# A change to a kernel

A Trainium2 kernel in raw Bass. Each change is traced through the code before it is run; then its result is given, and at the end why.

## The inputs

From the reference program:

~~~python
D_MODEL = 1024
BATCH = 1
SEQ = 512
DEPTH = 2
GRID_W = 64
D_GROUP = 256
N_GROUPS = 4
D_MIX = N_GROUPS * D_GROUP
HEAD_DIM = 64
CONV_A_WIDTH = 31
CONV_B_WIDTH = 3
SWA_Q_HEADS = D_GROUP // HEAD_DIM
SWA_KV_HEADS = 2
SWA_WINDOW = 128
SWA_BLOCK = 128
NA_HEADS = D_GROUP // HEAD_DIM
NA_KH_MAX = 8
NA_KW = 16
ROPE_THETA = 10000.0
EPS = 1e-6
NEG_INF = -1e30
SPLIT_SIZES = (
    D_GROUP, D_GROUP, D_GROUP,
    D_GROUP, D_GROUP, D_GROUP, D_GROUP,
    SWA_Q_HEADS * HEAD_DIM, SWA_KV_HEADS * HEAD_DIM,
    SWA_KV_HEADS * HEAD_DIM, D_GROUP,
    NA_HEADS * HEAD_DIM, NA_HEADS * HEAD_DIM,
    NA_HEADS * HEAD_DIM, D_GROUP,
)
D_IN = sum(SPLIT_SIZES)
POOL_GROUPS = 4
POOL_GROUP_DIM = D_MODEL // 16
POOL_WIDTH = POOL_GROUPS * POOL_GROUP_DIM
POOL_WINDOWS = (2, 4, 8, 16)
MLA_HEADS = 8
MLA_NOPE_DIM = D_MODEL // 16
MLA_ROPE_DIM = D_MODEL // 32
MLA_V_DIM = D_MODEL // 16
MLA_Q_RANK = 3 * D_MODEL // 8
MLA_KV_RANK = D_MODEL // 4
Q_BLOCK = 128
LRU_HEADS = 4
def setup_inputs(seed=0):
    out = dict(first_inputs(seed))
    for name, value in second_inputs(seed + 1).items():
        if name != "x":
            out[name + "_2"] = value
    return out
def setup_inputs(seed=0):
    import zlib
    import numpy as np
    out = dict(_drawn_inputs(seed))
    spreads = {}
    factors = {'conv_a_b': 4.096,
     'ln_a_g': 3.239,
     'ln_a_b': 8.0,
     'swa_sink': 8.0,
     'na_rpb': 8.0,
     'g_q_2': 8.0,
     'g_kv_2': 6.788,
     'b_lru_a_2': 48.336,
     'b_lru_x_2': 23.309,
     'b_gate_2': 8.0}
    for name, (base, spread) in spreads.items():
        noise = np.random.default_rng([zlib.crc32(name.encode()), seed]).standard_normal(out[name].shape)
        drawn = base * np.exp(spread * noise) if base else spread * noise
        out[name] = __import__('jax').numpy.asarray(drawn.astype(out[name].dtype))
    for name, factor in factors.items():
        out[name] = (out[name] * factor).astype(out[name].dtype)
    return out
~~~

## The kernel

This version passes the check below. Parts that the changes do not touch are left out, as marked.

~~~python
from contextlib import ExitStack
import numpy as np
import concourse.bass as bass
from concourse import mybir
F32 = mybir.dt.float32
F32R = mybir.dt.float32r
ALU = mybir.AluOpType
ACT = mybir.ActivationFunctionType
P = 128
S = 512
D = 1024
KT = D // P
DEPTH = 2
EPS = 1e-6
# ... lines 15 to 17 left out
CONV_A = 31
PAD_A = CONV_A // 2
POOLPAD = 16
# ... lines 21 to 25 left out
for _k, _w in (("conv_a_w", 2 * CONV_A), ("conv_a_b", 2), ("ln_g", 2), ("ln_b", 2),
# ... lines 27 to 39 left out
class Count:
    def __init__(self, sem, start, segments):
        self.sem, self.start, self.at_, off = sem, start, {}, 0
        for seg, reps, names in segments:
            for k, name in enumerate(names):
                assert (seg, name) not in self.at_, name
                self.at_[seg, name] = (off + k + 1, len(names))
            off += reps * len(names)
        self.total = off
        COUNTS.append(self)
    def at(self, l, name, seg="", i=0):
        k, step = self.at_[seg, name]
        return l * self.total + i * step + (self.start + k)
    def end(self):
        return self.start + DEPTH * self.total
class Own:
    def __init__(self, sem):
        self.sem, self.base, self.n, self.recent, self.outer = sem, 0, 0, [], []
    def step(self):
        self.n += 1
        self.recent.append((self.sem, self.base + self.n))
        return 1
    def reach(self, sem, value):
        self.recent.append((sem, value))
        return 1
    def event(self, count, l, name, seg="", i=0):
        return self.reach(count.sem, count.at(l, name, seg, i))
    def last(self, behind=0):
        return self.recent[max(0, len(self.recent) - 1 - behind)]
    def enter(self, i, per):
        self.outer.append((self.base, self.n, per))
        self.base, self.n = self.base + self.n + i * per, 0
        self.recent = 3 * [(self.sem, self.base)]
    def leave(self, times):
        base, n, per = self.outer.pop()
        assert self.n == per, f"the body counts {self.n}, not {per}"
        self.base, self.n = base, n + times * per
        self.recent = 3 * [(self.sem, self.base + self.n)]
B1_UNITS = ["a0", "a1", "dq", "dk", "dv", "dz", "bc", "bx", "bb", "cq", "ck", "cz", "bz", "az", "o0", "o1", "o2", "o3"]
B1_CHUNKS = [n for u in B1_UNITS for n in (("av" + u[1], "au" + u[1]) if u in ("a0", "a1") else (u + "0", u + "1"))]
# ... lines 80 to 86 stand in the diff
DVE_STEPS_H = 49
DVE_STEPS_M = 7
DVE_STEPS_F = 9
STEPS = 8
# ... lines 91 to 98 stand in the diff
        if i == STEPS:
            out += ["cq0", "cq1", "ck0", "ck1", "cv"]
        if i == 1:
            out.append("dv1")
        out += [f"pt{i}a"] if i < STEPS else [f"pt{i}a", f"pt{i}b"]
        fill = FILL.get(i, "")
        if i == LN_STEP + 4:
            out.append("y" + FILL[i - 1])
        if fill[:2] in ("bz", "az") and i != LN_STEP + 3:
            out.append("y" + fill)
        out.append(f"y{i}")
    return out
def filled(name):
    return [i for i, n in FILL.items() if n == name][0]
def head_names(jj):
    out = [f"k{jj}0", f"k{jj}1", f"q{jj}0", f"v{jj}"]
    for s in range(4):
        out += [f"pt{jj}{s}{b}" for b in ("ab" if s % 2 else "a")]
        if s == 0:
            out.append(f"q{jj}1")
        out.append(f"y{jj}{s}")
    return out
def build(nc, dram):
    COUNTS.clear()
    with ExitStack() as ctx:
        _build(nc, dram, ctx)
def _build(nc, dram, ctx):
    def sem(name):
        return ctx.enter_context(nc.semaphore(name))
    def sb(name, shape, dt=F32, where=ctx):
        return where.enter_context(nc.sbuf_tensor(name, shape, dt))
    def two(name, shape, where=ctx):
        return (sb(name + "_hi", shape, F32R, where), sb(name + "_lo", shape, F32R, where))
    X = sb("X", [P, KT, S])
# ... lines 133 to 135 left out
    W = two("W", [P, 2, 2048])
    PRE = sb("PRE", [P, 2, S])
    TMP = sb("TMP", [P, 2, S])
    ident = sb("ident", [P, P])
    ones = sb("ones", [P, P])
    PR = sb("PR", [P, 2, S])
    SM = sb("SM", [P, 16])
    NR = sb("NR", [P, 8])
    MEAN = sb("MEAN", [P, 8])
    EPA = sb("EPA", [P, 4])
    GX = sb("GX", [P, 2 * KT])
    SPARES = sb("SPARES", [P, 4])
    spare, spare_a, spare_v, EPSC = (SPARES[:, n:n + 1] for n in range(4))
    PARF = sb("PARF", [P, 6 * KT])
    banks = [ctx.enter_context(nc.psum_tensor(f"bank{i}", [P, S], F32)) for i in range(8)]
    G, SC, TB, OB, NB = banks[0:2], banks[2:4], banks[4:6], banks[6], banks[7]
    w_raw = [sem("w_raw0"), sem("w_raw1")]
    w_hi = sem("w_hi")
    w_lo = sem("w_lo")
    consts_in = sem("consts_in")
    gains_in = sem("gains_in")
    x_in = [sem(f"x_in{k}") for k in range(4)]
    start = sem("start")
    par_in = sem("par_in")
    bias_in = [sem("bias_in0"), sem("bias_in1")]
    rope_in = sem("rope_in")
    x_out = sem("x_out")
    ln_in, ln_out, ls_ready = sem("ln_in"), sem("ln_out"), sem("ls_ready")
    ls_abs, ls_exp = sem("ls_abs"), sem("ls_exp")
    act_step, dve_step, pool_step = sem("act_step"), sem("dve_step"), sem("pool_step")
    class Block:
        pass
    b1 = Block()
    b1.done = Count(sem("proj_done1"), 1, [("", 1, B1_CHUNKS)])
    split_names = b1_splits()
    b1.hi = Count(sem("split_hi1"), 0, [("", 1, split_names)])
    b1.lo = Count(sem("split_lo1"), 0, [("", 1, split_names)])
    b1.pre = Count(sem("pre1"), 0, [("", 1, [n for n in split_names if n[0] in "my"
# ... lines 174 to 181 stand in the diff
    b1.ex = Count(sem("exp1"), 0, [("", 1, steps)])
    b1.pn = Count(sem("probs1"), 0, [("", 1, steps)])
    b1.tr = Count(sem("transposed1"), 0, [("", 1, steps)])
    b1.pv = Count(sem("attended1"), 1, [("", 1, steps)])
    norms1 = ["n", "mean", "var"]
    b1.acc = Count(sem("norm_acc1"), 0, [("", 1, norms1)])
    b1.ss = Count(sem("norm_sum1"), 0, [("", 1, norms1)])
    b1.ms = Count(sem("norm_mean1"), 0, [("", 1, ["n"])])
    b1.rt = Count(sem("norm_root1"), 0, [("", 1, ["n", "var"])])
    b1.dg = Count(sem("norm_diag1"), 0, [("", 1, ["n", "var"])])
    b1.bc = Count(sem("norm_spread1"), 0, [("", 1, ["n", "var"])])
    b1.vt = Count(sem("values_rows1"), 0, [("", 1, ["0", "1"])])
    b1.vd = Count(sem("values_done1"), 0, [("", 1, ["0", "1"])])
    b1.layer = Count(sem("layer1"), 1, [("", 1, ["end"])])
    b2 = Block()
    lats = ["kv0", "kv1", "q00", "q01", "q2", "kr"]
    pair_chunks = [f"{n}{jj}{s}" for jj in range(2) for n, s in
                   (("k", 0), ("q", 0), ("q", 1), ("v", 0), ("g", 0), ("g", 1), ("g", 2), ("g", 3))]
    gates = ["t0", "t1"]
    outs = [f"o{m}" for m in range(KT)]
    ups, downs = [f"u{m}" for m in range(KT)], [f"d{m}" for m in range(KT)]
    pools = ["lr0", "lr1", "pl0", "pl1"]
    b2.done = Count(sem("proj_done2"), 1, [("", 1, lats), ("h", 2, pair_chunks), ("mid", 1, pools + gates),
                                            ("m", 3, gates), ("out", 1, outs), ("f0", 1, ups),
                                            ("f", 3, downs + ups), ("f3", 1, downs)])
    mid = ["uc0", "uc1", "pm0", "pm1", "lh0", "lh1", "py0", "py1"]
    norm_tiles = [f"n{k}" for k in range(KT)]
    sp = [("", 1, norm_tiles + ["l0", "l3", "l4", "l1", "l2", "kr"]),
          ("h", 2, head_names(0) + head_names(1)), ("mid", 1, mid),
          ("m", 3, ["b0", "b1"]), ("m3", 1, ["b0", "b1"]),
          ("n2", 1, [f"e{k}" for k in range(KT)]), ("f0", 1, ups), ("f", 3, ups)]
    b2.hi = Count(sem("split_hi2"), 0, sp)
    b2.lo = Count(sem("split_lo2"), 0, sp)
    qnames = [f"q{jj}{a}" for jj in range(2) for a in range(2)]
    b2.pre = Count(sem("pre2"), 0, [("", 1, ["l3", "l4", "kr"]), ("h", 2, qnames), ("mid", 1, mid),
# ... lines 217 to 223 left out
    b2.aux = Count(sem("act_aux2"), 2, [("h", 2, [c for c in pair_chunks if c[0] == "g"]),
# ... lines 225 to 239 left out
    b2.acc = Count(sem("norm_acc2"), 0, [("", 1, norms2)])
# ... lines 241 to 251 left out
    with m1:
# ... lines 253 to 263 left out
        CA = t1("CA", [P, 2, S])
        CBX = t1("CBX", [P, 2 * S + P])
        CB = CBX[:, 0:2 * S].rearrange("p (a n) -> p a n", a=2)
        VT = CBX[:, :].rearrange("p (a n) -> p a n", a=2)
        CX = t1("CX", [P, 2, S + 2])
# ... lines 269 to 271 left out
    with m2:
# ... lines 273 to 292 left out
        with m2b:
            UP = t2("UP", [P, 2, S + POOLPAD], F32, m2b)
# ... lines 295 to 324 left out
    def _(pool):
# ... lines 326 to 335 left out
        with pool.Fori(0, UNITS // 2) as i:
            for s in range(2):
                pool.wait_ge(w_hi, 2 * i + s + 1)
                for kt in range(KT):
                    part = slice(256 * kt, 256 * kt + 256)
                    ins = nc.gpsimd.tensor_tensor(W[1][:, s, part], W_raw[:, s, part],
                                                  W[0][:, s, part].bitcast(F32), ALU.subtract)
                ins.then_inc(w_lo, 1)
# ... lines 344 to 352 left out
    def tiles(src):
        return lambda p, k: src[p][:, k, :]
    def chunk_pairs(s, c, src, kts=range(KT), at=0):
        return [([w_tile(p, s, at + k, c * P, P) for p in range(2)],
                 [src[p][:, kt, :] for p in range(2)]) for k, kt in enumerate(kts)]
    def token_major(pe, out, s, c, src, kts=range(KT), at=0):
        for t in range(4):
            mm = three(pe, out[:, t * P:(t + 1) * P],
                       [([src(p, kt)[:, t * P:(t + 1) * P] for p in range(2)],
# ... lines 362 to 364 left out
    def by_tiles(pe, slot, src, ready, between={}, out=G):
        last = [None, None]
        for kt in range(KT):
# ... lines 368 to 370 left out
            for c in range(2):
                for a, b in ((0, 0), (0, 1), (1, 0)):
                    last[c] = pe.matmul(out[c][:, :], w_tile(a, slot, kt, c * P, P), src[b][:, kt, :],
# ... lines 374 to 376 left out
    def pe_norm(pe, b, l, name, acc):
        pe_sums(pe, b, l, name, (acc,))
        pe_spread(pe, b, l, name)
    def pe_sums(pe, b, l, name, accs, ready=None):
        count, at = ready or (b.acc, l)
        pe.wait_ge(count.sem, count.at(at, name))
        for n, acc in enumerate(accs):
            for t in range(4):
                mm = pe.matmul(NB[:, 4 * n + t:4 * n + t + 1], acc[:, t * P:(t + 1) * P], ones[:, 0:1],
                               start=True, stop=True, skip_group_check=True)
        mm.then_inc(b.ss.sem, 1)
    def pe_spread(pe, b, l, name, diagonal=TMP[:, 0, :], bank=NB):
# ... lines 389 to 400 left out
    def pe_attend(pe, reach, values, probs):
# ... lines 402 to 404 left out
        for k, (n, qs) in enumerate(blocks):
            lo, hi = qs[0] * P, (qs[-1] + 1) * P
            for a, b in ((0, 0), (0, 1), (1, 0)):
                mm = pe.matmul(OB[:, lo:hi], values(a, n), probs[b][:, n, lo:hi], start=(k == 0 and a == 0 and b == 0),
                               stop=(k == len(blocks) - 1 and a == 1), skip_group_check=True)
        return mm
    def b1_bank(name):
        kind = TB if name in ("av1", "au1", "dv0", "dv1") else SC if name[:2] == "dq" else G
# ... lines 413 to 442 left out
    def _(pe):
# ... lines 444 to 447 left out
        for l in range(DEPTH):
            RAW, NORMED = operands(l)
            def free_bank(n):
                if n < 2:
                    pe.wait_ge(b1.free.sem, b1.free.at(l, "av0") - 1)
                    return
                name = {"dk0": "av0", "dk1": "au0", "dv0": "av1", "dv1": "au1", "dz0": "dk0",
                        "dz1": "dk1"}.get(B1_CHUNKS[n], B1_CHUNKS[n - 2])
                if B1_CHUNKS[n] in ("av1", "au1", "dq0", "dq1"):
# ... lines 457 to 459 left out
                else:
                    reader = b1.aux if ("", name) in b1.aux.at_ else b1.lo
                    pe.wait_ge(reader.sem, reader.at(l, "cv" if name == "ck1" else name))
            def chunk(name):
# ... lines 464 to 478 left out
                else:
                    mm = three(pe, out[:, :], chunk_pairs(k % 2, c, RAW if name in ("av1", "au1") else NORMED))
# ... lines 481 to 495 left out
            def values(c):
# ... lines 497 to 499 left out
                for t in range(4):
                    mm = pe.transpose(NB[:, t * P:(t + 1) * P], VT[:, c, HD + t * P:HD + (t + 1) * P], ident[:, :])
# ... lines 502 to 513 left out
            def attend(i):
# ... lines 515 to 521 left out
                if i < STEPS:
                    pair = i // 4
                    for k, (tile, r0, r1, slot, w) in enumerate(near_tiles(i)):
                        to = (slot - (1 if slot else 0)) // 2 * P if w == 1 else 0
                        for a, b in ((0, 0), (0, 1), (1, 0)):
                            mm = pe.matmul(OB[:, to:to + w * P], AV[a][r0:r1, tile, pair * P:(pair + 1) * P],
# ... lines 528 to 539 left out
            if l:
                chunk("av1")
# ... lines 542 to 558 left out
            for i in range(2 * STEPS):
                if i == 1:
                    values(1)
                if i == STEPS:
# ... lines 563 to 565 left out
                    chunk("cz0")
# ... lines 567 to 571 left out
                if i == LN_STEP + 3:
                    pe_spread(pe, b1, l, "var")
                if i == LN_STEP + 1:
                    pe.wait_ge(b1.acc.sem, b1.acc.at(l, "mean"))
                    for c in range(2):
                        mm = pe.matmul(NB[:, :], ones[:, :], CA[:, c, :], start=(c == 0), stop=(c == 1))
                    mm.then_inc(b1.ss.sem, 1)
                if i == LN_STEP + 2:
# ... lines 580 to 587 left out
        for l in range(DEPTH):
# ... lines 589 to 593 left out
            for mm in by_tiles(pe, 0, H, lambda kt: pe.wait_ge(b2.lo.sem, b2.lo.at(l, f"n{kt}")),
                               {2: lambda: pe_sums(pe, b2, l, "n", (ACC2,) if l else (ACC2, ACCG)),
                                6: lambda: pe_spread(pe, b2, l, "n", bank=OB)}):
# ... lines 597 to 613 left out
            for j in range(2):
                pe.wait_ge(b2.lo.sem, b2.lo.at(l, "l2"))
                for jj in range(2):
# ... lines 617 to 635 left out
                    token_major(pe, NB, slot, 1, lat, (3, 4), 3).then_inc(b2.done.sem, 1)
# ... lines 637 to 690 left out
            def small(name, src, operand, out):
                pe.wait_ge(b2.lo.sem, b2.lo.at(l, src, "mid"))
# ... lines 693 to 700 left out
            for c in range(2):
                small(f"a{c}", f"uc{c}", 6 + c, TB[c])
                small(f"x{c}", f"uc{c}", 6 + c, (OB, NB)[c])
# ... lines 704 to 710 left out
            def branches(seg, i):
                for c in range(2):
                    pe.wait_ge(b2.brf.sem, b2.brf.at(l, str(c), seg, i) - 2)
                    pe.wait_ge(b2.aux.sem, b2.aux.at(l, "rx1", "mid"))
                    pool_, mla, lru = ((SC[0], TB[0], SC[1]), (TB[1], OB, NB))[c]
# ... lines 716 to 728 left out
            pe.wait_ge(b2.lo.sem, b2.lo.at(l, "b1", "m", 2))
# ... lines 730 to 732 left out
            pe.wait_ge(b2.lo.sem, b2.lo.at(l, "b1", "m3"))
# ... lines 734 to 741 left out
            def up(first, seg, i, bank_read):
                for n in range(KT):
# ... lines 744 to 747 left out
                    else:
                        pe.wait_ge(b2.aux.sem, b2.aux.at(l, f"u{n - 2}", seg, i))
# ... lines 750 to 758 left out
            def down(first, seg, i, last_up):
                for n in range(KT):
                    if n % 2 == 0:
                        pe.wait_ge(w_lo, first + n // 2 + 3)
                    if n < 2:
                        pe.wait_ge(b2.aux.sem, last_up(b2.aux, 6 + n))
# ... lines 765 to 782 left out
        pe_sums(pe, bf, 0, "n", (ACC2,), (b2.acc, DEPTH))
        pe_spread(pe, bf, 0, "n", bank=OB)
    @block.scalar
    def _(act):
        own = Own(act_step)
        def load(dst, src, sem_):
            act.dma_start(dst, src).then_inc(sem_, 16)
# ... lines 790 to 792 left out
        for dst, src in ((ident[:, :], "ident"), (MS[:, :], "window"), (NM[:, :], "columns")):
            load(dst, dram[src], consts_in)
        def prep(b, l, k, after, step=0, back=0):
# ... lines 796 to 810 left out
        def root_of_sums(b, l, name, n):
# ... lines 812 to 815 left out
            nc.scalar.activation(NR[:, 0:4], NB[:, 0:4], ACT.Sqrt, bias=EPSC[:, :], scale=1.0 / n) \
                .then_inc(b.rt.sem, own.event(b.rt, l, name))
        def exps(b, l, name, reach, scale, sink=None, seg="", i=0):
            act.wait_ge(b.red.sem, b.red.at(l, name, seg, i))
            for q in range(2):
# ... lines 821 to 827 left out
                ins = nc.scalar.activation(part, part, ACT.Exp, bias=SM[:, 2 + q:3 + q], scale=scale, accum_out=SM[:, 4 + q:5 + q])
                if q:
                    ins.then_inc(b.ex.sem, own.event(b.ex, l, name, seg, i))
                else:
                    ins.then_inc(act_step, own.step())
# ... lines 833 to 855 left out
        for l in range(DEPTH):
            RAW, NORMED = operands(l)
            def begin(name):
# ... lines 859 to 862 left out
                if k == 1:
                    prep(1, l, 1, (b1.done, l, "av0"), back=1)
                else:
                    prep(1, l, k, (b1.done, l, B1_CHUNKS[2 * k - 3]))
            def chunk(name, begun=False):
# ... lines 868 to 886 left out
                elif kind in ("dz", "cz", "bz", "az"):
                    act.wait_ge(*own.last(1))
                    nc.scalar.activation(TH, bank_[:, :], ACT.Tanh, scale=0.5) \
                        .then_inc(b1.aux.sem, own.event(b1.aux, l, name))
                elif kind == "bc":
                    act.wait_ge(*own.last(1))
                    nc.scalar.activation(CB[:, c, :], bank_[:, :], ACT.Copy) \
                        .then_inc(b1.aux.sem, own.event(b1.aux, l, name))
# ... lines 895 to 909 left out
            begin("av0")
            root(b1, l, "n")
            begin("av1")
# ... lines 913 to 917 left out
            for c in range(2):
                act.wait_ge(b1.free.sem, b1.free.at(l, f"av{c}"))
                act.wait_ge(*own.last(1))
                nc.scalar.activation(CA[:, c, :], CA[:, c, :], ACT.Tanh, scale=0.5) \
                    .then_inc(b1.aux.sem, own.event(b1.aux, l, f"av{c}"))
# ... lines 923 to 934 left out
            def values(c):
                act.wait_ge(b1.vd.sem, b1.vd.at(l, str(c)))
                hi(b1, l, f"dv{c}", AV[0][:, :, c * P:(c + 1) * P], NB[:, :].rearrange("p (t n) -> p t n", t=4))
# ... lines 938 to 940 left out
            for i in range(2 * STEPS):
                if i == STEPS:
# ... lines 943 to 945 left out
                    chunk("cz0")
# ... lines 947 to 957 left out
                if i == LN_STEP + 3:
                    begin(FILL[i])
                if i == LN_STEP + 4:
                    chunk(FILL[i - 1], begun=True)
                if i in FILL and i != LN_STEP + 3:
                    chunk(FILL[i])
                if i == LN_STEP + 2:
# ... lines 965 to 973 left out
                if i == LN_STEP + 3:
                    for c in range(2):
                        act.wait_ge(ln_in, 2 * l + (c + 1))
                        act.wait_ge(*own.last(1))
                        nc.scalar.activation(TMP[:, c, :], CA[:, c, :], ACT.Tanh, scale=0.5) \
                            .then_inc(b1.aux.sem, own.event(b1.aux, l, f"ln{c}"))
# ... lines 980 to 999 left out
        for l in range(DEPTH):
# ... lines 1001 to 1025 left out
            for j in range(2):
                for jj in range(2):
# ... lines 1028 to 1042 left out
                    hi(b2, l, f"v{jj}", V2[0][:, :, :], NB[:, :].rearrange("p (t n) -> p t n", t=4), "h", j)
                    softmax(0)
                    for s in range(4):
# ... lines 1046 to 1063 left out
                        nc.scalar.activation(gate, gate, ACT.Tanh, bias=HB[:, bass.ds(4 * j + (4 + col), 1)],
                                             scale=0.5) \
                            .then_inc(b2.aux.sem, own.event(b2.aux, l, f"g{jj}{s}", "h", j))
# ... lines 1067 to 1069 left out
                        hi(b2, l, f"y{jj}{s}",
                           Y[0][r, bass.ds(2 * j + (2 + jj), 1), half * 256:(half + 1) * 256].rearrange(
                               "p a n -> p (a n)"), OB[r, 0:256], "h", j)
# ... lines 1073 to 1081 left out
            for c in range(2):
                act.wait_ge(b2.sm.sem, b2.sm.at(l, f"a{c}"))
                act.wait_ge(*own.last(1))
                nc.scalar.activation(L[:, c, 1, :], TB[c][:, :], ACT.Tanh, bias=HB[:, c:c + 1], scale=0.5) \
                    .then_inc(b2.aux.sem, own.event(b2.aux, l, f"ra{c}", "mid"))
                act.wait_ge(b2.sm.sem, b2.sm.at(l, f"x{c}"))
                act.wait_ge(*own.last(1))
                nc.scalar.activation(L[:, c, 2, :], (OB, NB)[c][:, :], ACT.Tanh, bias=HB[:, 2 + c:3 + c], scale=0.5) \
                    .then_inc(b2.aux.sem, own.event(b2.aux, l, f"rx{c}", "mid"))
# ... lines 1091 to 1093 left out
                nc.scalar.activation(L[:, c, 3, :], L[:, c, 1, :], ACT.Tanh, bias=LS[:, 12 + c:13 + c],
                                     scale=LS[:, 12 + c:13 + c]) \
                    .then_inc(b2.aux.sem, own.event(b2.aux, l, f"lt{c}", "mid"))
                act.wait_ge(*own.last(1))
                nc.scalar.activation(L[:, c, 4, :], L[:, c, 1, :], ACT.Exp, bias=LS[:, 14 + c:15 + c],
                                     scale=LS[:, 14 + c:15 + c]) \
                    .then_inc(b2.aux.sem, own.event(b2.aux, l, f"la{c}", "mid"))
                act.wait_ge(*own.last(0))
                nc.scalar.activation(L[:, c, 1, :], L[:, c, 4, :], ACT.Square) \
                    .then_inc(b2.aux.sem, own.event(b2.aux, l, f"sq{c}", "mid"))
# ... lines 1104 to 1106 left out
            for c in range(2):
                act.wait_ge(b2.lru.sem, b2.lru.at(l, f"c{c}"))
                act.wait_ge(*own.last(1))
                nc.scalar.activation(L[:, c, 1, :], L[:, c, 3, :], ACT.Sqrt) \
                    .then_inc(b2.aux.sem, own.event(b2.aux, l, f"rt{c}", "mid"))
            def gate_tanh(turn, seg, i, first, chunks=range(2)):
                for c in chunks:
                    act.wait_ge(b2.free.sem, b2.free.at(l, f"t{c}", seg, i))
                    act.wait_ge(*own.last(1))
                    nc.scalar.activation(PR[:, c, :], PR[:, c, :], ACT.Tanh, scale=0.5,
                                         bias=HB[:, bass.ds(turn + (first + c), 1)]) \
                        .then_inc(b2.aux.sem, own.event(b2.aux, l, f"t{c}", seg, i))
# ... lines 1119 to 1151 left out
            def up(k, step, seg, i, before):
                for n in range(KT):
# ... lines 1154 to 1159 left out
                    nc.scalar.activation(TMP[:, n % 2, :], G[n % 2][:, :], ACT.Relu) \
                        .then_inc(b2.aux.sem, own.event(b2.aux, l, f"u{n}", seg, i))
# ... lines 1162 to 1192 left out
    def _(dve):
        own = Own(dve_step)
        def lo(b, l, name, out, in_, hi_, seg="", i=0, half=False, behind=1):
            dve.wait_ge(b.hi.sem, b.hi.at(l, name, seg, i))
            dve.wait_ge(*own.last(behind))
            if half:
                ins = nc.vector.scalar_tensor_tensor(out, in_, 0.5, hi_.bitcast(F32), ALU.mult, ALU.subtract)
            else:
                ins = nc.vector.tensor_tensor(out, in_, hi_.bitcast(F32), ALU.subtract)
            ins.then_inc(b.lo.sem, own.event(b.lo, l, name, seg, i))
# ... lines 1203 to 1212 left out
        def diagonal(b, l, name, out, col):
            for t in range(4):
                dve.wait_ge(*own.last(1 if t else 0))
                ins = nc.vector.tensor_scalar(out[:, t * P:(t + 1) * P], ident[:, :], NR[:, col + t:col + t + 1],
                                              None, ALU.mult)
                if t == 3:
                    ins.then_inc(b.dg.sem, own.event(b.dg, l, name))
                else:
                    ins.then_inc(dve_step, own.step())
# ... lines 1222 to 1260 left out
        def mean(b, l, name, n=D, eps=None):
            dve.wait_ge(b.ss.sem, b.ss.at(l, name))
            dve.wait_ge(*own.last(1))
            if eps is None:
                ins = nc.vector.tensor_scalar(MEAN[:, 0:4], NB[:, 0:4], 1.0 / n, EPS, ALU.mult, ALU.add)
            else:
                ins = nc.vector.scalar_tensor_tensor(MEAN[:, 0:4], NB[:, 0:4], 1.0 / n, eps, ALU.mult, ALU.add)
            ins.then_inc(b.ms.sem, own.event(b.ms, l, name))
        def spread_scale(b, l, name):
            dve.wait_ge(b.ss.sem, b.ss.at(l, name))
            dve.wait_ge(*own.last(1))
            nc.vector.tensor_scalar(NR[:, 0:4], NB[:, 0:4], 1.0 / D, EPS, ALU.mult, ALU.add).then_inc(dve_step, own.step())
            dve.wait_ge(*own.last(0))
            nc.vector.reciprocal(NR[:, 0:4], NR[:, 0:4]).then_inc(dve_step, own.step())
            for t in range(4):
                dve.wait_ge(*own.last(1 if t else 0))
                ins = nc.vector.tensor_scalar(PR[:, 1, t * P:(t + 1) * P], ident[:, :], NR[:, t:t + 1], None, ALU.mult)
                if t == 3:
                    ins.then_inc(b.dg.sem, own.event(b.dg, l, name))
                else:
                    ins.then_inc(dve_step, own.step())
# ... lines 1282 to 1286 left out
        def squares(acc, src, first, ready=None):
            dve.wait_ge(*own.last(0))
            nc.vector.tensor_tensor(acc if first else PRE[:, 1, :], src, src, ALU.mult).then_inc(dve_step, own.step())
            if not first:
                dve.wait_ge(*own.last(0))
                ins = nc.vector.tensor_tensor(acc, acc, PRE[:, 1, :], ALU.add)
                if ready:
                    ins.then_inc(ready[0].sem, own.event(ready[0], ready[1], "n"))
                else:
                    ins.then_inc(dve_step, own.step())
# ... lines 1297 to 1312 left out
        def normalise(b, l, name, reach, sink, seg="", i=0):
# ... lines 1314 to 1318 left out
            nc.vector.reciprocal(SM[:, 6:8], SM[:, 4:6]).then_inc(dve_step, own.step())
            for q in range(2):
                dve.wait_ge(*own.last(q))
                part = PR[:, q, reach[q][0]:reach[q][1]]
                ins = nc.vector.tensor_scalar(part, part, SM[:, 6 + q:7 + q], None, ALU.mult)
                if q:
                    ins.then_inc(b.pn.sem, own.event(b.pn, l, name, seg, i))
                else:
                    ins.then_inc(dve_step, own.step())
        for tile in (HA, CX, PR):
            nc.vector.memset(tile[:, :, :], 0.0).then_inc(dve_step, own.step())
        dve.wait_ge(start, 1)
        dve.wait_ge(gains_in, 16)
        between, mix = (PARF[:, g:g + KT] for g in (GAINS["between"], GAINS["b2"][0]))
        dve.wait_ge(*own.last(1))
        nc.vector.tensor_tensor(GX[:, 0:KT], between, mix, ALU.mult).then_inc(dve_step, own.step())
        dve.wait_ge(*own.last(1))
        nc.vector.tensor_tensor(GX[:, KT:2 * KT], between, between, ALU.mult).then_inc(dve_step, own.step())
        for k in range(KT):
            if k % 2 == 0:
                dve.wait_ge(x_in[k // 2], 16)
            squares(ACC1[:, :], X[:, k, :], k == 0, (b1.acc, 0) if k == KT - 1 else None)
            norm_lo(b1, 0, k, PARF[:, k:k + 1])
        dve.wait_ge(consts_in, 16 * N_CONST)
        for l in range(DEPTH):
            dve.wait_ge(par_in, 16 * l + 16)
            dve.wait_ge(*own.last(1))
            nc.vector.tensor_scalar(PAR1[:, P1["conv_a_w"]:P1["conv_a_w"] + 2 * CONV_A], PAR1[:,
                                    P1["conv_a_w"]:P1["conv_a_w"] + 2 * CONV_A], 0.5, None, ALU.mult) \
                .then_inc(dve_step, own.step())
            RAW, NORMED = operands(l)
            mean(b1, l, "n")
            diagonals(b1, l, "n")
            dve.wait_ge(*own.last(1))
# ... lines 1353 to 1371 stand in the diff
                    if half == 0:
                        dve.wait_ge(bias_in[h % 2], 32 * l + 16 * (h // 2 + 1))
                        dve.wait_ge(*own.last(1))
                        nc.vector.scalar_tensor_tensor(BT[:, h % 2, :], BT[:, h % 2, :], 8.0, NM[:, :], ALU.mult,
                                                       ALU.add).then_inc(dve_step, own.step())
                    masks = [BT[:, h % 2, a:b] for a, b in (((0, 192), (192, 448)), ((192, 448), (448, 640)))[half]]
                    row_max(b1, l, str(i), b1_columns(i), masks, 0.125, 1.0)
                else:
                    masks = []
                    for q, (lo_, hi_) in enumerate(b1_reach(i)):
                        at = P * (b1_keys(i)[0] - 2 * (i % 2) - q + 2)
                        masks.append(MS[:, at + P * lo_:at + P * hi_])
                    row_max(b1, l, str(i), b1_columns(i), masks, 0.125, 1.0, sink=P1["sink"] + (i - STEPS) // 2)
            def softmax_rest(i):
                normalise(b1, l, str(i), b1_columns(i), True if i >= STEPS else None)
            def rope(name, c):
                bank_ = G[c]
                dve.wait_ge(*own.last(1))
                nc.vector.tensor_tensor(TMP[:, 0, :], bank_[:, :], COS1, ALU.mult).then_inc(dve_step, own.step())
                for q in range(2):
                    to, of = slice((q ^ 1) * HD, (q ^ 1) * HD + HD), slice(q * HD, q * HD + HD)
                    dve.wait_ge(*own.last(1))
                    ins = nc.vector.tensor_tensor(TMP[to, 1, :], bank_[of, :], SIN1[of, :], ALU.mult)
                    if q:
                        ins.then_inc(b1.free.sem, own.event(b1.free, l, name))
                    else:
                        ins.then_inc(dve_step, own.step())
                dve.wait_ge(*own.last(0))
                nc.vector.tensor_tensor(PRE[:, c, :], TMP[:, 0, :], TMP[:, 1, :], ALU.add) \
                    .then_inc(b1.pre.sem, own.event(b1.pre, l, name))
            def chunk(name):
                kind, c, bank_ = name[:2], B1_CHUNKS.index(name) % 2, b1_bank(name)
                if kind in ("bc", "o0"):
                    return
# ... lines 1406 to 1409 left out
                elif kind in ("dz", "cz"):
                    dve.wait_ge(b1.aux.sem, b1.aux.at(l, name))
# ... lines 1412 to 1416 left out
                elif kind == "bx":
                    dve.wait_ge(b1.aux.sem, b1.aux.at(l, f"bc{c}"))
# ... lines 1419 to 1421 left out
                    for j in range(3):
                        src, w = CX[:, c, j:j + S], par("conv_b_w", c * 3 + j)
                        if j == 0:
                            dve.wait_ge(*own.last(0))
                            nc.vector.tensor_scalar(CB[:, c, :], src, w, None, ALU.mult) \
                                .then_inc(dve_step, own.step())
                        else:
                            dve.wait_ge(*own.last(0))
                            nc.vector.scalar_tensor_tensor(CB[:, c, :], src, w, CB[:, c, :], ALU.mult, ALU.add) \
# ... lines 1431 to 1435 left out
                elif kind in ("bz", "az"):
                    i = [k for k, n in FILL.items() if n == name][0]
                    pre = PRE[:, (i + 1) % 2, :]
                    dve.wait_ge(b1.aux.sem, b1.aux.at(l, name))
# ... lines 1440 to 1442 left out
                    src, scale, tile = (CB, 0.5, 2 + c) if kind == "bz" else (CA, 0.25, c)
                    dve.wait_ge(*own.last(0))
                    nc.vector.scalar_tensor_tensor(pre, pre, scale, src[:, c, :], ALU.mult, ALU.mult) \
# ... lines 1446 to 1473 left out
            for k in range(KT + 1):
                if k < KT:
                    col = GAINS["b1"][l] + k
                    dve.wait_ge(*own.last(0))
                    nc.vector.scalar_tensor_tensor(PRE[:, k % 2, :], X[:, k, :], PARF[:, col:col + 1], NB[:, :],
                                                   ALU.mult, ALU.mult) \
                        .then_inc(b1.pre.sem, own.event(b1.pre, l, f"m{k}"))
                if k:
                    lo(b1, l, f"m{k - 1}", NORMED[1][:, k - 1, :], PRE[:, (k - 1) % 2, :], NORMED[0][:, k - 1, :])
                if k in (2, 6):
                    c = k // 4
                    for name, to in ((f"av{c}", CA[:, c, :]), (f"au{c}", HA[:, c, PAD_A:PAD_A + S])):
                        dve.wait_ge(b1.done.sem, b1.done.at(l, name))
                        dve.wait_ge(*own.last(1))
                        nc.vector.tensor_tensor(to, b1_bank(name)[:, :], RB1, ALU.mult) \
                            .then_inc(b1.free.sem, own.event(b1.free, l, name))
            for c in range(2):
                dve.wait_ge(b1.aux.sem, b1.aux.at(l, f"av{c}"))
                dve.wait_ge(*own.last(1))
                nc.vector.scalar_tensor_tensor(HA[:, c, PAD_A:PAD_A + S], CA[:, c, :], 1.0,
                                               HA[:, c, PAD_A:PAD_A + S], ALU.add, ALU.mult) \
                    .then_inc(dve_step, own.step())
            dve.wait_ge(*own.last(0))
            nc.vector.memset(spare_v[:, :], 0.0).then_inc(dve_step, own.step())
            conv_a(FIRST_TAPS[0])
            chunk("dq0")
            chunk("dq1")
            conv_a(FIRST_TAPS[1])
            chunk("dk0")
            conv_a(FIRST_TAPS[2])
            chunk("dk1")
            conv_a(FIRST_TAPS[3])
            softmax_max(0)
            conv_a(FIRST_TAPS[4])
            softmax_rest(0)
# ... lines 1509 to 1514 stand in the diff
                    lo_y(i - 1)
                if i == 1:
                    values(1)
                if i == STEPS:
                    for name in ("cq0", "cq1", "ck0", "ck1"):
                        chunk(name)
                    softmax_max(i)
                    softmax_rest(i)
                    chunk("cz0")
                if i < STEPS:
                    lo(b1, l, f"pt{i}a", near(PT1[1], i), TB[i % 2][:, :], near(PT1[0], i))
                else:
                    lo(b1, l, f"pt{i}a", PT1[1][:, 0:2, :], TB[0][:, :].rearrange("p (a n) -> p a n", a=2),
                       PT1[0][:, 0:2, :])
                    lo(b1, l, f"pt{i}b", PT1[1][:, 2, :], TB[1][:, 0:256], PT1[0][:, 2, :])
                n_taps = TAPS.get(i, 0)
                if i % STEPS < STEPS - 1:
                    softmax_max(i + 1)
                    conv_a(n_taps // 4)
                    n_taps -= n_taps // 4
                    softmax_rest(i + 1)
                conv_a(n_taps)
                if i == LN_STEP:
                    mark(b1.acc, l, "mean")
                if i == LN_STEP + 4:
                    chunk(FILL[i - 1])
                if i in FILL and i != LN_STEP + 3:
                    chunk(FILL[i])
                if i == LN_STEP + 1:
                    dve.wait_ge(b1.ss.sem, b1.ss.at(l, "mean"))
                    for c in range(2):
                        dve.wait_ge(*own.last(1))
                        nc.vector.scalar_tensor_tensor(CA[:, c, :], NB[:, :], -1.0 / (2 * P), CA[:, c, :],
                                                       ALU.mult, ALU.add) \
                            .then_inc(dve_step, own.step())
                    dve.wait_ge(*own.last(1))
                    nc.vector.tensor_tensor(ACC1[:, :], CA[:, 0, :], CA[:, 0, :], ALU.mult) \
                        .then_inc(dve_step, own.step())
                    dve.wait_ge(*own.last(1))
                    nc.vector.tensor_tensor(PRE[:, 0, :], CA[:, 1, :], CA[:, 1, :], ALU.mult) \
                        .then_inc(dve_step, own.step())
                    dve.wait_ge(*own.last(0))
                    nc.vector.tensor_tensor(ACC1[:, :], ACC1[:, :], PRE[:, 0, :], ALU.add) \
                        .then_inc(b1.acc.sem, own.event(b1.acc, l, "var"))
                if i == LN_STEP + 2:
# ... lines 1560 to 1565 left out
                nc.vector.scalar_tensor_tensor(PRE[r, i % 2, 0:256], OB[of:of + HD, 0:256], 0.5, ZB[r, h // 2,
                                               half * 256:(half + 1) * 256], ALU.mult, ALU.mult) \
                    .then_inc(b1.pre.sem, own.event(b1.pre, l, f"y{i}"))
                if i == LN_STEP + 3:
                    dve.wait_ge(b1.bc.sem, b1.bc.at(l, "var"))
                    for c in range(2):
                        dve.wait_ge(*own.last(1))
                        nc.vector.tensor_tensor(CA[:, c, :], CA[:, c, :], NB[:, :], ALU.mult) \
                            .then_inc(dve_step, own.step())
                        dve.wait_ge(*own.last(0))
                        nc.vector.tensor_scalar(CA[:, c, :], CA[:, c, :], par("ln_g", c), par("ln_b", c),
                                                ALU.mult, ALU.add).then_inc(ln_in, own.reach(ln_in, 2 * l + (c + 1)))
                    for c in range(2):
                        dve.wait_ge(b1.aux.sem, b1.aux.at(l, f"ln{c}"))
                        dve.wait_ge(*own.last(1))
                        ins = nc.vector.scalar_tensor_tensor(CA[:, c, :], TMP[:, c, :], 1.0, CA[:, c, :],
                                                            ALU.add, ALU.mult)
                        if c:
                            ins.then_inc(ln_out, own.reach(ln_out, l + 1))
                        else:
                            ins.then_inc(dve_step, own.step())
            lo_y(2 * STEPS - 1)
            assert next(taps, None) is None
            mark(b1.layer, l, "end")
            for k in range(KT):
# ... lines 1591 to 1595 left out
                if l + 1 < DEPTH:
                    squares(ACC1[:, :], X[:, k, :], k == 0, (b1.acc, l + 1) if k == KT - 1 else None)
                    col = GAINS["b1"][l + 1] + k
                    norm_lo(b1, l + 1, k, PARF[:, col:col + 1], NORMED)
                else:
# ... lines 1601 to 1608 left out
                    else:
                        nc.vector.scalar_tensor_tensor(ACCG, square, gain2, ACCG, ALU.mult, ALU.add) \
                            .then_inc(b2.acc.sem, own.event(b2.acc, 0, "n"))
# ... lines 1612 to 1614 left out
        def final_norm():
            for k in range(KT):
                col = GAINS["last"] + k
                dve.wait_ge(*own.last(1))
                nc.vector.scalar_tensor_tensor(X[:, k, :], X[:, k, :], PARF[:, col:col + 1], OB[:, :],
# ... lines 1620 to 1626 left out
        for l in range(DEPTH):
            if l:
                mean(b2, l, "n")
            else:
                dve.wait_ge(b2.ss.sem, b2.ss.at(l, "n"))
                dve.wait_ge(*own.last(1))
                nc.vector.tensor_scalar(MEAN[:, 4:8], NB[:, 0:4], 1.0 / D, EPS, ALU.mult, ALU.add) \
# ... lines 1634 to 1637 left out
                nc.vector.scalar_tensor_tensor(MEAN[:, 0:4], NB[:, 4:8], 1.0 / D, EPA[:, :], ALU.mult, ALU.add) \
# ... lines 1639 to 1647 left out
            def par(name, k=0):
                return PAR2[:, P2[name] + k:P2[name] + k + 1]
            dve.wait_ge(b2.bc.sem, b2.bc.at(l, "n"))
            dve.wait_ge(*own.last(1))
            nc.vector.tensor_copy(RB2[:, :], OB[:, :]).then_inc(dve_step, own.step())
# ... lines 1653 to 1658 left out
            mark(b2.acc, l, "kv")
            def q_latent(k):
# ... lines 1661 to 1664 left out
                nc.vector.scalar_tensor_tensor(lat(1, k), GT[:, 2 + k, :], par("g_lat", k), lat(0, k).bitcast(F32),
# ... lines 1666 to 1668 left out
                if k == 2:
                    mark(b2.acc, l, "q")
# ... lines 1671 to 1677 left out
            for k in (3, 4):
                dve.wait_ge(*own.last(1))
                nc.vector.scalar_tensor_tensor(PRE[:, k % 2, :], GT[:, k - 3, :], par("g_lat", k),
                                               NB[:, :], ALU.mult, ALU.mult) \
# ... lines 1682 to 1703 left out
            nc.vector.tensor_tensor(QS, CS2[:, :], NB[:, :], ALU.mult).then_inc(dve_step, own.step())
            dve.wait_ge(b2.hi.sem, b2.hi.at(l, "kr"))
            for a in range(2):
                dve.wait_ge(*own.last(1))
                ins = nc.vector.tensor_tensor(K2[1][64:96, a, :], PRE[64:96, 1, :], K2[0][64:96, a,
                                              :].bitcast(F32), ALU.subtract)
                if a:
                    ins.then_inc(b2.lo.sem, own.event(b2.lo, l, "kr"))
                else:
                    ins.then_inc(dve_step, own.step())
            dve.wait_ge(*own.last(1))
            nc.vector.memset(spare_v[:, :], 0.0).then_inc(dve_step, own.step())
            for j in range(2):
                for jj in range(2):
# ... lines 1718 to 1728 left out
                    def softmax(s):
                        masks = [MC[:, 384 - P * qb:512] for qb in (2 * (s % 2), 2 * (s % 2) + 1)]
                        row_max(b2, l, f"{jj}{s}", columns(b2_reach(s)), masks, 1.0, 96.0 ** -0.5, "h", j)
                        if s == 0:
                            lo(b2, l, f"v{jj}", V2[1][:, :, :], NB[:, :].rearrange("p (t n) -> p t n", t=4),
# ... lines 1734 to 1737 left out
                    def lo_y(s):
# ... lines 1739 to 1743 left out
                        lo(b2, l, f"y{jj}{s}", at(1), OB[r, 0:256], at(0), "h", j)
# ... lines 1745 to 1780 left out
            for c in range(2):
                receive(f"lr{c}", c)
                for t in range(4):
                    src, w = UP[:, c, POOLPAD - 3 + t:POOLPAD - 3 + t + S], par("conv_w", 4 * c + t)
                    dve.wait_ge(*own.last(0))
                    if t == 0:
                        nc.vector.tensor_scalar(L[:, c, 0, :], src, w, par("conv_b", c), ALU.mult, ALU.add) \
                            .then_inc(dve_step, own.step())
                    elif t < 3:
                        nc.vector.scalar_tensor_tensor(L[:, c, 0, :], src, w, L[:, c, 0, :], ALU.mult, ALU.add) \
                            .then_inc(dve_step, own.step())
                    else:
                        nc.vector.scalar_tensor_tensor(L[:, c, 0, :], src, w, L[:, c, 0, :], ALU.mult, ALU.add) \
# ... lines 1794 to 1797 left out
            for c in range(2):
# ... lines 1799 to 1812 left out
                for g, (sum_, w) in enumerate(sums):
# ... lines 1814 to 1823 left out
                    ins = nc.vector.tensor_tensor(PRE[r, c, 0:POOLPAD], PRE[r, c, 0:POOLPAD], u[r,
                                                  POOLPAD:2 * POOLPAD], ALU.subtract)
                    if g:
                        ins.then_inc(b2.pre.sem, own.event(b2.pre, l, f"pm{c}", "mid"))
                    else:
                        ins.then_inc(dve_step, own.step())
            for c in range(2):
                dve.wait_ge(b2.aux.sem, b2.aux.at(l, f"sq{c}", "mid"))
# ... lines 1832 to 1845 left out
            for c in range(2):
                dve.wait_ge(b2.aux.sem, b2.aux.at(l, f"rt{c}", "mid"))
# ... lines 1848 to 1855 left out
            for c in range(2):
                dve.wait_ge(b2.sm.sem, b2.sm.at(l, f"p{c}"))
                dve.wait_ge(*own.last(1))
                nc.vector.tensor_scalar(PRE[:, c, :], SC[c][:, :], par("scale", c), None, ALU.mult) \
# ... lines 1860 to 1865 left out
            def merged(seg, i, gates_at, tile):
                for c in range(2):
                    A_, B_, C_ = ((SC[0], TB[0], SC[1]), (TB[1], OB, NB))[c]
                    dve.wait_ge(b2.br.sem, b2.br.at(l, str(c), seg, i))
                    dve.wait_ge(b2.aux.sem, gates_at(c))
# ... lines 1871 to 1890 left out
            with dve.Fori(0, 3) as m:
                own.enter(m, DVE_STEPS_M)
                merged("m", m, lambda c: b2.aux.at(l, f"t{c}", "m", m) - 2, 2 * m)
# ... lines 1894 to 1898 left out
            merged("m3", 0, lambda c: b2.aux.at(l, f"t{c}", "m", 2), 6)
            for k in range(KT):
# ... lines 1901 to 1909 left out
                nc.vector.scalar_tensor_tensor(H[1][:, k, :], X[:, k, :], par("g_ffn", k), H[0][:, k, :].bitcast(F32),
# ... lines 1911 to 1915 left out
            mark(b2.acc, l, "e")
# ... lines 1917 to 1920 left out
            def up(seg, i):
                for n in range(KT):
                    dve.wait_ge(b2.aux.sem, b2.aux.at(l, f"u{n}", seg, i))
# ... lines 1924 to 1927 left out
            def down(seg, i, after=False):
                for n in range(KT):
# ... lines 1930 to 1935 left out
                    ins = nc.vector.tensor_tensor(X[:, n, :], X[:, n, :], scaled_, ALU.add)
                    if not after:
                        ins.then_inc(dve_step, own.step())
                        continue
                    ins.then_inc(b2.pre.sem, own.event(b2.pre, l, f"x{n}", seg))
                    squares(ACC2, X[:, n, :], n == 0, (b2.acc, l + 1) if n == KT - 1 else None)
# ... lines 1942 to 1947 left out
            nc.vector.tensor_copy(RB, NB[:, :]).then_inc(dve_step, own.step())
# ... lines 1949 to 2047 left out
def pack_params(a):
    par1, par2 = [], []
    for l in range(DEPTH):
        taps_a = a["conv_a_w"][l].reshape(CONV_A, 2, P).transpose(2, 1, 0).reshape(P, -1)
        taps_b = a["conv_b_w"][l].reshape(3, 2, P).transpose(2, 1, 0).reshape(P, -1)
        par1.append(np.concatenate([taps_a, columns_of(a["conv_a_b"][l]),
                                    columns_of(a["ln_a_g"][l]), columns_of(a["ln_a_b"][l]), taps_b,
                                    np.tile(a["swa_sink"][l][None, :], (P, 1))], 1))
        taps = a["conv_w_2"][l].reshape(4, 2, P).transpose(2, 1, 0).reshape(P, -1)
        par2.append(np.concatenate([columns_of(a["pool_scale_2"][l]),
                                    columns_of(a["g_q_2"][l]), columns_of(a["g_kv_2"][l]), taps,
# ... lines 2059 to 2093 left out
~~~

## The check

Each version is built for the chip and then run in the instruction-level simulator with its race detector on. The run must end, and the outputs must be finite and agree with the reference within bounds. A version can fail by a data race, a semaphore race, a deadlock, NaN or inf, wrong values, a read of memory that it has not written, or a refusal by the build. The simulator fills memory that was never written with NaN and refuses most reads of bytes that still belong to an earlier tile.

## Change 1, to the kernel above

~~~diff
--- before.py
+++ after.py
@@ -80,7 +80,7 @@
 B1_COLS = {"dq": 2560, "dk": 2816, "dv": 3072, "dz": 3328, "bc": 1024, "bx": 1280,
            "cq": 1792, "ck": 2048, "cz": 2304, "bb": 768, "bz": 1536, "az": 512}
 N_CONST = 3
-LN_STEP = 6
+LN_STEP = 7
 ACT_STEPS_H = 9
 ACT_STEPS_M = 1
 ACT_STEPS_F = 1
@@ -91,8 +91,8 @@
 FILL = {0: "dz0", 1: "dz1", 2: "bc0", 3: "bc1", 4: "bx0", 5: "bx1", 6: "bb0", 7: "bb1",
         8: "cz1", 9: "bz0", 10: "bz1", 11: "az0", 12: "az1", 14: "o00", 15: "o01"}
 LAST_Y = 5
-FIRST_TAPS = (15, 5, 6, 5, 2)
-TAPS = {0: 5, 1: 5, 2: 6, 3: 6, 4: 3, 5: 2, 6: 2}
+FIRST_TAPS = (6, 4, 7, 6, 2, 6)
+TAPS = {1: 6, 2: 6, 3: 6, 4: 3, 5: 3, 6: 4, 7: 3}
 def b1_splits():
     out = [f"n{k}" for k in range(KT)] + [f"m{k}" for k in range(KT)] + ["dq0", "dq1", "dk0", "dk1", "dv0"]
     for i in range(2 * STEPS):
@@ -174,8 +174,8 @@
                                               or n in ("cq0", "cq1", "ck0")])])
     freed = [c for c in B1_CHUNKS if c[:2] not in ("dq", "dk", "dv", "bc") and c != "ck1"]
     b1.free = Count(sem("proj_free1"), 1, [("", 1, freed)])
-    b1.aux = Count(sem("act_aux1"), 0, [("", 1, ["av0", "av1", "dz0", "dz1", "bc0", "bc1", "cz0", "cz1", "ln0", "ln1",
-                                                 "bz0", "bz1", "az0", "az1"])])
+    b1.aux = Count(sem("act_aux1"), 0, [("", 1, ["av0", "av1", "dz0", "dz1", "bc0", "bc1", "cz0", "cz1", "bz0", "ln0",
+                                                 "ln1", "bz1", "az0", "az1"])])
     steps = [str(i) for i in range(2 * STEPS)]
     b1.sc = Count(sem("scores1"), 0, [("", 1, steps)])
     b1.red = Count(sem("rowmax1"), 0, [("", 1, steps)])
@@ -1353,19 +1353,19 @@
             nc.vector.tensor_copy(RB1[:, :], NB[:, :]).then_inc(dve_step, own.step())
             def par(name, k=0):
                 return PAR1[:, P1[name] + k:P1[name] + k + 1]
-            taps = iter([(j, c) for j in range(CONV_A) for c in range(2)])
+            taps = iter([(j, c) for c in range(2) for j in range(CONV_A)])
             def conv_a(n):
                 for _ in range(n):
                     j, c = next(taps)
                     src, w = HA[:, c, j:j + S], par("conv_a_w", c * CONV_A + j)
+                    acc = (OB, NB)[c][:, :]
+                    dve.wait_ge(*own.last(0))
                     if j == 0:
-                        dve.wait_ge(*own.last(1))
-                        nc.vector.tensor_scalar(CA[:, c, :], src, w, par("conv_a_b", c), ALU.mult, ALU.add) \
-                            .then_inc(dve_step, own.step())
+                        ins = nc.vector.tensor_scalar(acc, src, w, par("conv_a_b", c), ALU.mult, ALU.add)
                     else:
-                        dve.wait_ge(*own.last(1))
-                        nc.vector.scalar_tensor_tensor(CA[:, c, :], src, w, CA[:, c, :], ALU.mult, ALU.add) \
-                            .then_inc(dve_step, own.step())
+                        ins = nc.vector.scalar_tensor_tensor(acc if j < CONV_A - 1 else CA[:, c, :], src, w, acc,
+                                                             ALU.mult, ALU.add)
+                    ins.then_inc(dve_step, own.step())
             def softmax_max(i):
                 if i < STEPS:
                     h, half = i // 2, i % 2
@@ -1509,6 +1509,7 @@
             def values(c):
                 lo(b1, l, f"dv{c}", AV[1][:, :, c * P:(c + 1) * P], NB[:, :].rearrange("p (t n) -> p t n", t=4),
                    AV[0][:, :, c * P:(c + 1) * P])
+            conv_a(FIRST_TAPS[5])
             values(0)
             for i in range(2 * STEPS):
                 if i:
~~~

### Trace

1. The hunks in order.
 - `LN_STEP` goes from 6 to 7. This moves the layer-norm work on CA, NB, ACC1, PRE[:,0], TMP and `ln_in`/`ln_out`.
 - `FIRST_TAPS` gets six entries, and `TAPS` now covers steps 1 to 7.
 - `b1.aux` places bz0 before ln0.
 - `conv_a` runs channel 0 and then channel 1, accumulating in banks OB and NB. The last tap goes to CA, and every wait is `own.last(0)`.
 - `conv_a(FIRST_TAPS[5])` is added before `values(0)`.

2. Tap totals. 6+4+7+6+2+6 = 31, which is all of c=0 before the loop. 6+6+6+3+3+4+3 = 31, which is all of c=1 in steps 1 to 7. The sum is 62 = 2·CONV_A, so `assert next(taps, None) is None` holds. Step 0 calls `conv_a(0)`. Step 1 calls 1 and then 5. Step 4 calls 0 and then 3. Step 7 skips the softmax branch (7 % 8 is not below 7) and runs all 3. The mean is marked after that, at `if i == LN_STEP`.

3. Operand legality. Tap 0 reads HA in SBUF and writes fp32 PSUM. Later taps read one SBUF tensor and one PSUM tensor. The Trainium skill's PSUM page permits VectorE one PSUM tensor input and 4-byte writes. One acc is 512 fp32, exactly one 2 KiB bank. Tap 0 writes the whole bank before any tap reads it. j=30 reads the bank and writes CA, so both CA channels are complete.

4. In-place accumulation on consecutive instructions. Each tap reads what the previous one wrote. `dve.wait_ge(*own.last(0))` waits for exactly that increment, including across separate calls where other instructions intervened.

5. Does OB still hold live data when c=0 starts? In layer 0 nothing earlier has used it. In layer 1 its last reader is y15 of layer 0 on VectorE. That reader is followed by `lo_y(15)`, the mark and the whole X update, whose waits cover it. The PE write behind y15 had to finish before that read.

6. Can `attend(0)` write OB while a c=0 tap is in flight? Its wait lines are left out, but it consumes PT1. VectorE issues tap 30, then lo dv0, then lo pt0a. The latter waits `own.last(1)`, which is tap 30, so its increment implies tap 30 is finished. A consumer of PT1's low half is therefore ordered behind all of c=0.

7. NB and c=1. RB1 and the m-loop read NB before `values(0)`. Value transposes for c=0 and c=1 land in NB, and ScalarE and VectorE read them. At i=1 VectorE runs `values(1)`, which waits on `hi` dv1. ScalarE issues that only after `b1.vd`, so PE and ScalarE are both finished with NB. The first c=1 tap comes later in the same iteration behind `own.last(0)`, so there is no bank collision. In steps 2 to 7 the printed PE targets are OB for attention, with `b1_bank` giving TB, SC or G. The next NB writer is the mean matmul at i=8, behind `b1.acc` "mean", marked after the last tap. The body of `mark` is left out.

8. CA during the deferred work. CA[:,0,:] is written by tap 30 of c=0. Its previous readers are the two VectorE products into HA, which come before the spare_v memset. The old value has no later reader. CA[:,1,:] is untouched until step 7.

9. Counter orders. In ScalarE's loop, i=8 gives cz0 and cz1 and i=9 gives bz0. At i=10 there is only `begin("bz1")`, then ln0 and ln1. i=11 gives bz1 and az0, and i=12 gives az1. The new `b1.aux` list matches item for item. `b1_splits` derives ybz0 at 9, nothing extra at 10, and ybz1 then yaz0 at 11. VectorE chunks follow the same conditions.

10. Dependencies of the moved gates. bz0 and bz1 multiply CB, not CA. az0 at 11 reads CA after the VectorE multiply at the end of step 10. For bz1, `pre` is PRE[:,1] (i=10), for az0 it is PRE[:,0], and y11 uses PRE[:,1]. The old version had the mirrored pattern at step 10, so the parity swaps consistently.

11. Step 8 now holds both rope and the mean. Rope uses TMP and PRE at the start of the step, while the norm diagonal is built in TMP only at step 9. Scratch PRE[:,0] is overwritten after cq0 and ck0, whose low halves wait on the ScalarE splits. The chunk lines calling those `lo`s are left out.

12. Does y8 meet that scratch? The add into ACC1 reads PRE[:,0], and then y8 writes PRE[r,0,0:256]. At the old step 7, y7 wrote PRE[:,1]. The `own.last` wait in front of y8 is in the left-out lines. With distance 0 the write is ordered. With distance 1 the preceding same-engine read is not. The m-loop uses distance 0 for the same reuse. This stays unresolved and cannot be counted as a proven fault.

13. Deadlock around the mean. PE at i=8 waits for a mark from VectorE's step 7. VectorE's step 8 waits for `ss` "mean" only after its chunks. "var" is produced in VectorE's step 8 and consumed by PE at 9, and the spread is at 10 on both sides. No printed wait closes a cycle.

14. Weighing. Counts, bank lifetimes and the aux order are consistent. The riskiest new access is the c=1 accumulator in NB, closed by `values(1)` waiting on `hi` dv1 before the first tap and by the "mean" mark after the last. The residual risk is the reuse of PRE[:,0] by y8, which would appear as a data race. The forecast is a pass with moderate confidence.

Verdict before the run: it passes the check (chance of passing: 62 in 100).

### Result

The version passed the check. It also gave the right result on a Trainium2 chip.

## Why change 1 passed

A near version deadlocked:

~~~text
DeadlockException: Deadlock detected!
simulate(): machine quiescent with 29 timeline(s) still parked — deadlock:
  core 0 I-11964: parked on SemWait { wait: SyncWait { sync_type: semaphore, id: 129, ant_name: Some("act_aux1"), wait_mode: sem_ge_imm, wait_value: Some(11), wait_reg: None }, receive_overhead_ns: 11 }
  core 0 I-1237: parked on SemWait { wait: SyncWait { sync_type: semaphore, id: 140, ant_name: Some("norm_diag1"), wait_mode: sem_ge_imm, wait_value: Some(2), wait_reg: None }, receive_overhead_ns: 29 }
[cut]
~~~

From that version to this one:

~~~diff
--- before.py
+++ after.py
@@ -175,6 +175,6 @@
     freed = [c for c in B1_CHUNKS if c[:2] not in ("dq", "dk", "dv", "bc") and c != "ck1"]
     b1.free = Count(sem("proj_free1"), 1, [("", 1, freed)])
-    b1.aux = Count(sem("act_aux1"), 0, [("", 1, ["av0", "av1", "dz0", "dz1", "bc0", "bc1", "cz0", "cz1", "ln0", "ln1",
-                                                 "bz0", "bz1", "az0", "az1"])])
+    b1.aux = Count(sem("act_aux1"), 0, [("", 1, ["av0", "av1", "dz0", "dz1", "bc0", "bc1", "cz0", "cz1", "bz0", "ln0",
+                                                 "ln1", "bz1", "az0", "az1"])])
     steps = [str(i) for i in range(2 * STEPS)]
     b1.sc = Count(sem("scores1"), 0, [("", 1, steps)])
~~~

`LN_STEP = 7` moves the layer-norm tanhs one step later on ScalarE. With `FILL`, step 8 issues cz1 and step 9 issues bz0; step 10 only begins bz1 and issues ln0 and ln1; bz1 follows at 11. `Count` turns list position into a semaphore value, while each instruction only adds 1, so the list must match the issue order. The new `b1.aux` list does: cz1 is 8, bz0 9, ln0 10, ln1 11, bz1 12.

The near version kept "ln0", "ln1" before "bz0", so bz0 was named 11. In layer 0 its tanh raises `act_aux1` only from 8 to 9. VectorE's chunk waits at step 9 with `dve.wait_ge(b1.aux.sem, b1.aux.at(l, name))`, that is for 11. The increments to 10 and 11 are ln0 and ln1, which need `ln_in` from VectorE's step 10, so the wait can never be met. This matches "act_aux1" parked at 11. The message does not name the engine; VectorE is likely, though a ScalarE wait on its own recorded event could carry the same value. The park on "norm_diag1" at 2 is likely PE's spread for "var": VectorE's work for `LN_STEP + 2` comes after the stuck chunk.

The deciding rule is in the code: positions in a `Count` must equal the real increment order.

The trace in hindsight. The forecast was right. Step 9 decided it: it lists cz0 and cz1, bz0, the layer-norm pair, then bz1 and az0, then az1, and matches them with the new list. The recount agrees, as do both tap sums of 31. Step 4 is false in one point: after other VectorE instructions, `own.last(0)` names the newest recorded event and not the previous tap's increment, so across separate calls the tap is covered only because that later event follows it on the same engine. Step 8 is loose: of the two products into HA only the one for c=0 reads CA[:,0,:], and ScalarE's in-place tanh reads it before that. Neither changes the forecast. Step 13 looked for a cycle only around the mean, "var" and the spread, and did not compute what a stale list would do at bz0. Step 12 left the wait before y8 open; the passing simulator run, with its race detector, shows no race there, and the chip run gave the right result, but the line itself is not printed. Steps 6, 11 and 13 lean in part on left-out lines of attention, the chunks and the diagonal.

To carry over. When a step constant moves work on an engine whose increments are named by a position list, write out the new issue order and compare it item by item with the list. A wait numbered past its own producer can depend on work that comes after the waiter.
